# A change to a kernel

A Trainium2 kernel in raw Bass. Each change is traced through the code before it is run; then its result is given, and at the end why.

## The inputs

From the reference program:

~~~python
D_MODEL = 1024
BATCH = 1
SEQ = 256
DEPTH = 2
Q_BLOCK = 128
A_HEADS = 4
A_DH = 64
A_DV = 2 * A_DH
B_HEADS = 8
B_DH = 64
B_PATTERNS = ((128, 1), (512, 4), (2048, 16))
C_HEADS = 8
C_Q_RANK = 384
C_KV_RANK = 256
C_NOPE = 64
C_ROPE = 32
C_DV = 64
ROPE_THETA = 10000.0
N_BRANCHES = 3
BRANCH_WIDTH = A_HEADS * A_DV
MEM_TOKENS = 256
X_HEADS = 4
X_DH = 64
N_GROUPS = 4
EXPERTS_PER_GROUP = 8
N_EXPERTS = N_GROUPS * EXPERTS_PER_GROUP
TOP_K = 2
D_EXPERT = 512
EXPERT_BLOCK = 128
NORM_EPS = 1e-6
COL_SIZES = (A_HEADS * 2 * A_DH, A_HEADS * 2 * A_DH, A_HEADS * A_DV,
             B_HEADS * B_DH, B_HEADS * B_DH, B_HEADS * B_DH,
             C_Q_RANK, C_KV_RANK, C_ROPE, N_BRANCHES * D_MODEL)
IN_COLS = sum(COL_SIZES)
kernel_name = 'hybrid_gated_encoder_block'
_drawn_inputs = setup_inputs
def setup_inputs(seed: int = 0) -> dict:
    key = jax.random.key(seed)
    ks = jax.random.split(key, 32)
    f32 = jnp.float32
    def nrm(k, shape, scale):
        return jax.random.normal(k, shape, f32) * scale
    def gain(k, shape):
        return 1.0 + 0.05 * jax.random.normal(k, shape, f32)
    L, D = DEPTH, D_MODEL
    return {
        'x': nrm(ks[0], (BATCH, SEQ, D), 1.0),
        'mem': nrm(ks[1], (BATCH, MEM_TOKENS, D), 1.0),
        'positions': jnp.broadcast_to(jnp.arange(SEQ, dtype=jnp.int32), (BATCH, SEQ)),
        'mix_norm_g': gain(ks[2], (L, D)),
        'w_in': nrm(ks[3], (L, D, IN_COLS), D ** -0.5),
        'diff_lambda': nrm(ks[4], (L, 4, A_DH), 0.1),
        'diff_subln_g': gain(ks[5], (L, A_DV)),
        'mla_q_norm_g': gain(ks[6], (L, C_Q_RANK)),
        'w_uq': nrm(ks[7], (L, C_Q_RANK, C_HEADS * (C_NOPE + C_ROPE)), C_Q_RANK ** -0.5),
        'mla_kv_norm_g': gain(ks[8], (L, C_KV_RANK)),
        'w_ukv': nrm(ks[9], (L, C_KV_RANK, C_HEADS * (C_NOPE + C_DV)), C_KV_RANK ** -0.5),
        'w_branch': nrm(ks[10], (L, N_BRANCHES, BRANCH_WIDTH, D), BRANCH_WIDTH ** -0.5),
        'w_out': nrm(ks[11], (L, D, D), D ** -0.5),
        'cross_norm_g': gain(ks[12], (L, D)),
        'mem_norm_g': gain(ks[13], (L, D)),
        'w_xq': nrm(ks[14], (L, D, X_HEADS * X_DH), D ** -0.5),
        'w_xkv': nrm(ks[15], (L, D, 2 * X_HEADS * X_DH), D ** -0.5),
        'w_xo': nrm(ks[16], (L, X_HEADS * X_DH, D), (X_HEADS * X_DH) ** -0.5),
        'ffn_norm_g': gain(ks[17], (L, D)),
        'w_group': nrm(ks[18], (L, D, N_GROUPS), D ** -0.5),
        'b_group': nrm(ks[19], (L, N_GROUPS), 0.01),
        'w_router': nrm(ks[20], (L, D, N_EXPERTS), D ** -0.5),
        'b_router': nrm(ks[21], (L, N_EXPERTS), 0.01),
        'w1': nrm(ks[22], (L, N_EXPERTS, D, D_EXPERT), D ** -0.5),
        'w3': nrm(ks[23], (L, N_EXPERTS, D, D_EXPERT), D ** -0.5),
        'w2': nrm(ks[24], (L, N_EXPERTS, D_EXPERT, D), D_EXPERT ** -0.5),
        'final_norm_g': gain(ks[25], (D,)),
    }
def setup_inputs(seed=0):
    import zlib
    import numpy as np
    out = dict(_drawn_inputs(seed))
    spreads = {}
    factors = {'mla_q_norm_g': 3.007, 'mla_kv_norm_g': 2.775, 'cross_norm_g': 3.116, 'b_router': 2.749}
    for name, (base, spread) in spreads.items():
        noise = np.random.default_rng([zlib.crc32(name.encode()), seed]).standard_normal(out[name].shape)
        drawn = base * np.exp(spread * noise) if base else spread * noise
        out[name] = __import__('jax').numpy.asarray(drawn.astype(out[name].dtype))
    for name, factor in factors.items():
        out[name] = (out[name] * factor).astype(out[name].dtype)
    return out
~~~

## The kernel

This version passes the check below. Parts that the changes do not touch are left out, as marked.

~~~python
import math
from contextlib import ExitStack
import concourse.bass as bass
from concourse import mybir
F32 = mybir.dt.float32
I32 = mybir.dt.int32
U32 = mybir.dt.uint32
ALU = mybir.AluOpType
ACT = mybir.ActivationFunctionType
AX_X = mybir.AxisListType.X
P = 128
DEPTH, D, SEQ = 2, 1024, 256
KD = D // P
TT = SEQ // P
A_HEADS, A_DH, A_DV = 4, 64, 128
B_HEADS, B_DH = 8, 64
B_PATTERNS = ((128, 1), (512, 4), (2048, 16))
C_HEADS, C_NOPE, C_ROPE, C_DV = 8, 64, 32, 64
C_Q_RANK, C_KV_RANK = 384, 256
C_DH = C_NOPE + C_ROPE
ROPE_THETA = 10000.0
X_HEADS, X_DH = 4, 64
N_BRANCHES, WIDTH = 3, 512
N_GROUPS, PER_GROUP, N_EXPERTS, D_EXPERT = 4, 8, 32, 512
EPS = 1e-6
TWO_PI = (6.28125, 0.0019350051879882812, 3.0199159795e-07)
NORM_BANKS = (3, 4, 6, 7)
SUM_BANKS = (0, 1, 2, 5)
CROSS_BANKS = (0, 1, 3, 4)
END_BANKS = (5, 2, 0, 1)
ROW_BANKS = (5, 1)
TURN_BANKS = {(1, 0): ((3, 0), (4, 0), (6, 0), (7, 0)), (1, 1): ((0, 0), (2, 0), (0, 2), (2, 2)),
              (2, 0): ((6, 0), (7, 0), (0, 0), (5, 0)), (2, 1): ((1, 0), (7, 2), (0, 2), (5, 2))}
SETUP_ANGLES = 24
ROUTE_STEPS = 24
GROUP_COLS = 8
ROOT_STEPS, HALF_ROOT_STEPS = 10, 12
ROOT_START = 0x5F3759DF
FAR = -1e30
RING = 12
SLOT = 2048
CAP = 32
QUAD = 4
QUADS = N_EXPERTS // QUAD
PASSES = SEQ // CAP
NPB = 3
ROWS_IN, ROWS_OUT = SLOT // D_EXPERT, SLOT // D
CHECK = 4
MEM_SQUARES, MEM_ROOT, MEM_TURN, MEM_KEYS, MEM_VALUES = 2, 3, 5, 6, 7
OFF_AQ, OFF_AK, OFF_AV = 0, 512, 1024
OFF_BQ, OFF_BK, OFF_BV = 1536, 2048, 2560
OFF_CQ, OFF_CKR, OFF_GATE = 3072, 3712, 3744
C_ID, C_BEFORE, C_ONES, C_IOTA, C_GID, C_INV, C_LAM = 0, 128, 256, 384, 417, 449, 450
C_STRIP = 456
STRIP = SEQ + P
C_TURN = C_STRIP + B_HEADS * STRIP
N_CONST = C_TURN + 3 * P
def slopes(n):
    return [2.0 ** (-8.0 * i / n) for i in range(1, n + 1)]
def lam_init(layer):
    return 0.8 - 0.6 * math.exp(-0.3 * layer)
def shape_constants():
    import numpy as np
    c = np.zeros((P, N_CONST), np.float32)
    r = np.arange(P)
    c[:, C_ID:C_ID + P] = r[:, None] == r[None, :]
    c[:, C_BEFORE:C_BEFORE + P] = r[:, None] < r[None, :]
    c[:, C_ONES:C_ONES + P] = 1.0
    half, e = C_ROPE // 2, r % C_ROPE
    same = e[:, None] == e[None, :]
    swap = 1.0 * (e[:, None] == e[None, :] - half) - 1.0 * (e[:, None] == e[None, :] + half)
    strip = r[:, None] // C_ROPE == r[None, :] // C_ROPE
    c[:, C_TURN:] = np.concatenate([same, swap, swap * strip], axis=1)
    c[:, C_IOTA:C_IOTA + N_EXPERTS + 1] = np.arange(N_EXPERTS + 1)
    c[:, C_GID:C_GID + N_EXPERTS] = np.arange(N_EXPERTS) // PER_GROUP
    inv = np.float32(ROPE_THETA) ** (-np.arange(0, C_ROPE, 2, dtype=np.float32) / np.float32(C_ROPE))
    c[:, C_INV] = np.concatenate([inv, inv])[e]
    for layer in range(DEPTH):
        c[:, C_LAM + layer] = lam_init(layer)
        c[:, C_LAM + DEPTH + layer] = 1.0 - lam_init(layer)
    dist = np.abs(np.arange(STRIP)[None, :] - P - r[:, None])
    times = sum((dist % dil == 0) & (dist <= win // (2 * dil) * dil) for win, dil in B_PATTERNS)
    many = np.where(times > 0, np.log(np.maximum(times, 1)), FAR)
    for h, s in enumerate(slopes(B_HEADS)):
        c[:, C_STRIP + h * STRIP:C_STRIP + (h + 1) * STRIP] = many - s * dist
# ... lines 86 to 91 stand in the diff
EARLY_DOUBLES = ("aq", "ak", "av", "bq", "bk", "bv")
AQ, AK, AV, BQ, BK, BV = range(6)
GATES = [(_pair, _n) for _pair in range(4) for _n in range(N_BRANCHES)]
GATE_DOUBLES = [(2 * _i, 2 * _i + 1) for _i in range(6)]
T_BRANCH = {}
def gate_col(g):
    return OFF_GATE + GATES[g][1] * D + GATES[g][0] * 256
def add_double(low, high):
    DOUBLES.append(len(TURNS))
    TURNS.extend([("in", low), ("in", high), ("sums", 0), ("sums", 1)])
def add_gates(n):
    add_double(*[gate_col(g) for g in GATE_DOUBLES[n]])
def add_branches(pair):
    for n in range(N_BRANCHES):
        T_BRANCH[pair, n] = len(TURNS) + n // 2
    TURNS.extend([("branch01", pair), ("branch2", pair)])
for _at in (OFF_AQ, OFF_AK, OFF_AV, OFF_BQ, OFF_BK):
    add_double(_at, _at + 256)
T_C = len(TURNS)
TURNS += [("in", OFF_CQ), ("in", OFF_CQ + 256), ("in_last", 3584)]
add_double(OFF_BV, OFF_BV + 256)
T_UQ = len(TURNS)
TURNS += [("uq", 0), ("uq", 384), ("ukv", 0)]
add_gates(0)
add_gates(1)
add_branches(0)
add_gates(2)
add_branches(1)
add_gates(3)
add_gates(4)
add_branches(2)
add_gates(5)
add_branches(3)
ND = len(DOUBLES)
NE = len(EARLY_DOUBLES)
DOUBLE_BANKS = [(0, 2, 1), (5, 3, 5), (2, 4, 2), (6, 7, 6), (0, 1, 0), (1, 0, 1),
                (0, 1, 0), (1, 0, 1), (5, 6, 5), (2, 3, 2), (4, 5, 4), (7, 2, 7)]
# ... lines 129 to 139 stand in the diff
TURNS += [("out", (_half, _kg)) for _half in range(2) for _kg in range(2)]
EXTRA = 10
AHEAD = [KD + i for i in range(7)] + [2 * KD, 2 * KD + 1, KD - 1]
AGAIN, AGAIN_AT = [KD - 2, KD - 1], [4, 5]
EMPTY = -(len(TURNS) - EXTRA - len(AGAIN)) % RING
Q_BASE = len(TURNS) - EXTRA - len(AGAIN)
PER_QUAD = 2 * KD + 2 * (D_EXPERT // P)
PER_LAYER = Q_BASE + QUADS * PER_QUAD + EMPTY
assert PER_QUAD % RING == 0 and PER_LAYER % RING == 0
CUT = len(TURNS) + RING
CUT_COLS = ((0, 512, 1), (512, 1024, 2), (1024, 2048, QUAD))
JOBS = [(n, T_C + i, 1, e) for i, (n, e) in enumerate([("c0", "dve"), ("c1", "dve"), ("c2", "dve")])]
JOBS += [("kr", None, 0, "dve"), ("cs", None, 0, "act"),
         ("cq0", T_UQ, 0, "act"), ("cqr", T_UQ, 1, "act"), ("cq1", T_UQ + 1, 1, "act"),
         ("ck0", T_UQ + 2, 0, "act"), ("cr", None, 0, "dve"), ("ck1", T_UQ + 2, 0, "dve"),
         ("as0", None, 0, "act"), ("as1", None, 0, "act"),
         ("cv0", T_UQ + 2, 0, "dve"), ("cv1", T_UQ + 2, 1, "dve")]
JOB_NAMES = [j[0] for j in JOBS]
FILL = {4: ["c0"], 6: ["c1"], 7: ["c2"], 8: ["kr", "cs"], 12: ["cq0"], 13: ["cqr", "cq1"], 14: ["ck0", "cr"],
        15: ["ck1", "as0", "as1"], 16: ["cv0"], 17: ["cv1"]}
HALF_FILL = {3: "c0", 5: "c1"}
assert JOB_NAMES == [n for i in sorted(FILL) for n in FILL[i]]
A0, B0, C0, X0, NI = 0, 8, 16, 24, 28
PRODUCED = X0 // 2 + NI - X0
OUTS = 14
SQUARES, SQUARES_AT = 12, {1: 0, 2: 4, 3: 8}
TURNED, TURNED_AT = 12, (0, 4, 8)
COPIES, COPIES_AT, COPIES_DVE = 10, (0, 2, 6), 8
END_ROOT_STEPS = 6
ROOTS = 4 * HALF_ROOT_STEPS + 2 * END_ROOT_STEPS
ROOTS_AT = {n: 2 * (n - 1) * HALF_ROOT_STEPS for n in (1, 2, 3)}
def unit(i):
    return divmod(i, 2) if i < X0 else (X0 // 2 + (i - X0) % 2, (i - X0) // 2)
LAG_T, LAG_PV, LAG_OUT = 2, 3, 4
def count_before(kind, n):
    return sum(kind(j) for j in JOBS[:n + 1])
def bass_hybrid_encoder(nc, x_in, mem_in, pos_in, mix_norm_g, w_in, diff_lambda, diff_subln_g, mla_q_norm_g,
                        w_uq, mla_kv_norm_g, w_ukv, w_branch, w_out, cross_norm_g, mem_norm_g, w_xq, w_xkv,
                        w_xo, ffn_norm_g, w_group, b_group, w_router, b_router, w1, w3, w2, final_norm_g,
                        consts, out):
    ctx = ExitStack()
    with ctx:
        def sb(name, shape, dt=F32):
            return ctx.enter_context(nc.sbuf_tensor(name, shape, dt))
        def sem(name):
            return ctx.enter_context(nc.semaphore(name))
        ring = sb("ring", [P, RING, SLOT])
        con = sb("con", [P, C_STRIP])
        shared = sb("shared", [P, B_HEADS * STRIP + 5 * SEQ])
        strips = shared[:, 0:B_HEADS * STRIP]
        cT = shared[:, B_HEADS * STRIP:].rearrange("p (c n) -> p c n", n=SEQ)
        x = sb("x", [P, TT, D])
        h = sb("h", [P, TT, D])
        hT = sb("hT", [P, KD, SEQ])
        gain = sb("gain", [P, D])
        q0 = sb("q0", [P, KD, SEQ])
        k0 = sb("k0", [P, 4, 2 * SEQ])
        v0 = sb("v0", [P, TT, 512])
        q1 = sb("q1", [P, 4, SEQ])
        k1 = sb("k1", [P, 4, 2 * SEQ])
        v1 = sb("v1", [P, TT, 512])
        kx_wide = sb("kx_wide", [P, 2, 4 * SEQ])
        kx = kx_wide[:, 0, 0:2 * SEQ].rearrange("p (a n) -> p a n", a=2)
        ka, kb = (k[:, 0:2, :].rearrange("p a (b n) -> p (a b) n", n=SEQ) for k in (k0, k1))
        vx = sb("vx", [P, TT, 256])
        prob = sb("prob", [P, NPB, 2, SEQ])
        probT = sb("probT", [P, 2, 2, TT, P])
        oa = sb("oa", [P, 4, SEQ])
        wide = kx_wide[:, 1, :].rearrange("p (a n) -> p a n", a=4)
        dist = sb("dist", [P, TT, SEQ])
        ropes = sb("ropes", [P, 2, SEQ])
        small = sb("small", [P, 64])
        flag = sb("flag", [P, 1], I32)
        gcol = sb("gcol", [P, DEPTH, 6])
        xcol = sb("xcol", [P, 2, KD])
        mcol = sb("mcol", [P, KD])
        mixcol = small[:, 28:28 + KD]
        lamt = sb("lamt", [P, DEPTH])
        stat = sb("stat", [P, 16])
        root = sb("root", [P, 2 * TT, 5])
# ... lines 220 to 226 left out
        before = con[:, C_BEFORE:C_BEFORE + P]
# ... lines 228 to 368 left out
        def double_out(n):
            if n in (AV, BV):
# ... lines 371 to 380 left out
        def double_bank(n, part):
            b = DOUBLE_BANKS[n][{"p1": 0, "p2": 0, "p6": 1, "p7": 1, "p4": 1, "q5": 2, "q3": 2}[part]]
            return bank[b][:, 0:SEQ].rearrange("p (c n) -> p c n", n=P)
        def double_spare(n):
            a = cT[:, 4, :] if n == NE else k1[:, 3, 0:SEQ] if n == BV else wide[:, 2 + n % 2, :]
# ... lines 386 to 674 left out
        def _(act):
# ... lines 676 to 749 left out
            def copy_double(l, n, parts=PARTS):
                c11, c21, c12, c22 = double_out(n)
                s = double_scale(n)
                for part in parts_of(n):
                    if part not in parts or part not in copies_of(n):
                        continue
                    wait_double_made(act, l, n, part)
                    b = double_bank(n, part)
                    if part == "p1":
                        last = nc.scalar.activation(c21, b, ACT.Copy, scale=s)
                    elif part == "p6":
                        last = nc.scalar.activation(c12, b, ACT.Copy, scale=-s)
                    elif part == "p2":
                        last = nc.scalar.activation(c11, b, ACT.Tanh if n >= NE else ACT.Copy, scale=s)
                    elif part == "p7":
                        last = nc.scalar.activation(c22, b, ACT.Copy, scale=-s)
                    else:
                        if l * ND + n >= 2:
                            act.wait_ge(double_joined, (l * ND + n - 2) * DOUBLE_JOINED + 3)
                        if n == NE + 1:
                            act.wait_ge(ca_normed, l * 6 + 6)
                        last = nc.scalar.activation(double_spare(n), b, ACT.Copy, scale=s)
                    last.then_inc(double_copied, 1)
# ... lines 773 to 800 left out
                nc.scalar.activation(yexp[:, 0:512], bank[6][:, :], ACT.Copy).then_inc(S["y_act"], 1)
            def load_mem():
                for t in range(TT):
                    act.dma_start(memx[:, t, :], mem_in[0, t * P:(t + 1) * P, :]).then_inc(mem_tile_in[t], 16)
            load_mem()
            act.dma_start(wxk, w_xkv[0, :, 0:256].rearrange("(k p) n -> p k n", p=P)).then_inc(first_wxk_in, 16)
            act.dma_start(x[:, :, :], x_in[0].rearrange("(t p) n -> p t n", p=P)).then_inc(x_in_s, 16)
            act.wait_ge(setup_pool, 1)
            nc.scalar.activation(small[:, 63:64], stat[:, 8:9], ACT.Square)
            mem_squares(0)
            mem_copies(0)
            first_squares()
            mem_row(0)
            for l in range(DEPTH):
                copy_hT(l)
                copy_double(l, 0)
                copy_double(l, 1)
                if l == 0:
                    act.wait_ge(setup_dve, SETUP_ANGLES)
                    nc.scalar.activation(ropes[:, 0, :], angles[:, 0, :], ACT.Sin)
                    nc.scalar.activation(ropes[:, 1, :], angles[:, 1, :], ACT.Sin)
                    nc.scalar.activation(small[:, 4:8], small[:, 0:4], ACT.Exp).then_inc(setup_act, 1)
                copy_double(l, 2)
                copy_double(l, 3)
                def exps(i):
                    pb, m = i % NPB, mx[:, i % NPB, :]
                    act.wait_ge(maxed, l * NI + (i + 1))
                    plain = i >= C0
                    t = unit(i)[1]
                    if X0 <= i:
                        act.wait_ge(root_step, root_done(l, 1, t))
                    if i >= NPB:
                        act.wait_ge(probs_turned, l * NI + (i - NPB + 1))
                    for j in range(2):
                        src = score_banks(i)[:, j, :] if plain else prob[:, pb, j, :]
                        last = nc.scalar.activation(prob[:, pb, j, :], src, ACT.Exp, bias=m[:, j:j + 1],
                                                    scale=rstd(t) if i >= X0 else 1.0, accum_out=sm[:, pb, j:j + 1])
                    last.then_inc(exped, 1)
                def copy_probsT(i):
                    act.wait_ge(probs_turned, l * NI + (i + 1))
                    u, b = unit(i)
                    n = 1 if i < B0 else 2
                    src = turn_bank(i)[:, 0:n * 256].rearrange("p (j c n) -> p j c n", c=TT, n=P)
                    if i < X0:
                        if i == 2:
                            wait_gain_used(act, l)
                        if u >= 2:
                            act.wait_ge(pv_done, l * PRODUCED + (u - 1))
                        dst = unit_probsT(u)[:, 0:n, :, b * P:(b + 1) * P]
                    else:
                        act.wait_ge(pv_done, l * PRODUCED + (X0 // 2 - 1 if i < X0 + 2 else X0 // 2 + i - X0 - 1))
                        dst = probT[:, i % 2, :, :, :]
                    nc.scalar.activation(dst, src, ACT.Copy).then_inc(probsT_copied, 1)
                for i in range(X0 + LAG_OUT):
                    if LAG_T <= i < X0 + LAG_T:
                        copy_probsT(i - LAG_T)
                    if i == 8:
                        wait_copied(act, l, "c2")
                        nc.scalar.activation(c_squares[2], cT[:, 4, :], ACT.Square).then_inc(ca_squared, 1)
                    if i < X0:
                        exps(i)
                    if i == 5:
                        wait_copied(act, l, "c0")
                        nc.scalar.activation(c_squares[0], cT[:, 0:2, :], ACT.Square).then_inc(ca_squared, 1)
                    if i == 7:
                        wait_copied(act, l, "c1")
                        nc.scalar.activation(c_squares[1], cT[:, 2:4, :], ACT.Square).then_inc(ca_squared, 1)
                    if i == 12:
                        act.wait_ge(out_copied, l * OUTS + 4)
                        act.wait_ge(ca_normed, l * 6 + 5)
                        nc.scalar.activation(wide[:, :, :], oa[:, :, :], ACT.Square).then_inc(ca_squared, 1)
                    for name in FILL.get(i, []):
                        if JOBS[JOB_NAMES.index(name)][3] == "act" and name != "cs":
                            if name == "cq0":
                                wait_copied(act, l, "cs")
                            job(l, name)
                    if i == 15:
                        wait_copied(act, l, "as1")
                        nc.scalar.activation(wide[:, :, :], wide[:, :, :], ACT.Exp, scale=-0.5).then_inc(ca_rstd, 1)
                    if i == 9:
# ... lines 881 to 886 stand in the diff
                        tanh_double(l, NE)
                tanh_double(l, NE + 1)
                copy_double(l, NE + 2)
                tanh_double(l, NE + 2)
                copy_double(l, NE + 3)
                copy_double(l, NE + 4, PARTS[:3])
                tanh_double(l, NE + 3)
                copy_double(l, NE + 4, PARTS[3:])
                tanh_double(l, NE + 4)
                copy_double(l, NE + 5)
                tanh_double(l, NE + 5)
                act.wait_ge(xcol_in, 48 + l * 32)
                def cross_queries(t):
                    act.wait_ge(xq_made, l * 2 + (t + 1))
                    nc.scalar.activation(q1[:, 0:2, t * P:(t + 1) * P], banks[:, t:2 * t + 2:t + 1, 0:P],
                                         ACT.Copy, scale=X_DH ** -0.5).then_inc(qx_copied, 1)
                half_squares(l, 1, 0, 0, h[:, 0, 0:512])
                half_squares(l, 1, 0, 1, h[:, 0, 512:1024])
                half_copies(l, 1, 0, 0)
                half_copies(l, 1, 0, 1)
                half_squares(l, 1, 1, 0, h[:, 1, 0:512])
                cross_queries(0)
                exps(X0)
                half_copies(l, 1, 1, 0)
                exps(X0 + 1)
                half_squares(l, 1, 1, 1, h[:, 1, 512:1024])
                half_copies(l, 1, 1, 1)
                copy_probsT(X0)
                cross_queries(1)
                copy_probsT(X0 + 1)
                exps(X0 + 2)
                exps(X0 + 3)
                copy_probsT(X0 + 2)
                copy_probsT(X0 + 3)
                act.wait_ge(hT_dve, l * COPIES_DVE + COPIES_AT[2])
                half_squares(l, 2, 0, 0, v0[:, 0, :])
                half_squares(l, 2, 0, 1, v0[:, 1, :])
                half_copies(l, 2, 0, 0)
                half_copies(l, 2, 0, 1)
                act.wait_ge(squared, l * SQUARES + SQUARES_AT[2] + 2)
                half_squares(l, 2, 1, 0, v0[:, 0, :])
                half_copies(l, 2, 1, 0)
                half_squares(l, 2, 1, 1, v0[:, 1, :])
                half_copies(l, 2, 1, 1)
                for t in range(TT):
                    act.wait_ge(gained, l * 4 + (2 * t + 2))
                    act.wait_ge(root_step, root_done(l, 2, t))
                    nc.scalar.activation(h[:, t, :], h[:, t, :], ACT.Copy, scale=rstd(t)).then_inc(h_made, 1)
                act.wait_ge(route_ask, l + 1)
                for t in range(TT):
                    nc.scalar.activation(small[:, 16 + 4 * t:20 + 4 * t], logit[:, t, 0:N_GROUPS], ACT.Exp,
                                         bias=small[:, 10 + t:11 + t], accum_out=small[:, 24 + 2 * t:25 + 2 * t])
                    nc.scalar.activation(small[:, 25 + 2 * t:26 + 2 * t], top[:, t, 2, 1:2], ACT.Exp,
                                         bias=small[:, 12 + t:13 + t]).then_inc(route_exp, 1)
                S = main_r
                first = bank[0][:, :].rearrange("p (c n) -> p c n", c=4)
                act.wait_ge(first_gathered, l + 1)
                nc.scalar.activation(xt[:, 0:2, :], bank[5][:, 0:2 * P].rearrange("p (c n) -> p c n", c=2), ACT.Copy).then_inc(first_xt, 1)
                act.wait_ge(S["gathered"], l * (2 * QUADS) + 1)
                nc.scalar.activation(xt[:, 2:4, :], first[:, 2:4, :], ACT.Copy).then_inc(S["xt_act"], 1)
                for q in range(QUADS):
                    if q == 1 and l < DEPTH - 1:
                        act.wait_ge(slot_free, done_at(l, 0, 2 * KD - 1))
                        load_mem()
                    if q == MEM_SQUARES and l < DEPTH - 1:
                        mem_squares(l + 1)
                    if q == MEM_TURN and l < DEPTH - 1:
                        mem_copies(l + 1)
                    if q == MEM_KEYS and l < DEPTH - 1:
                        mem_row(l + 1)
                    if q == CHECK:
                        act.wait_ge(placed, l + 1)
                        plain(act)
                        over = act.value_load(flag[0:1, 0:1], min_val=0, max_val=1)
                        with act.If(over > 0):
                            with act.Fori(0, PASSES - 1) as p:
                                with act.Fori(0, QUADS) as mq:
                                    rd = act.snap(more) + p * QUADS + mq
                                    experts_round(more_r, lambda e: e.wait_ge(more_free, rd * PER_QUAD + (RING + KD)),
                                                  rd, False, True)
# ... lines 967 to 992 left out
        def _(dve):
# ... lines 994 to 1210 left out
            def join_double(l, n):
# ... lines 1212 to 1214 left out
                wait_double_copied(dve, l, n, "p6")
                nc.vector.tensor_tensor(c12, c12, c21, ALU.subtract).then_inc(double_joined, 1)
                wait_double_copied(dve, l, n, "p7")
                nc.vector.tensor_tensor(c22, c22, c21, ALU.subtract).then_inc(double_joined, 1)
                wait_double_copied(dve, l, n, "q5")
                dve.wait_ge(double_joined, done + 2)
                nc.vector.tensor_tensor(c22, c22, double_spare(n), ALU.add).then_inc(double_joined, 1)
                wait_double_made(dve, l, n, "p4")
                nc.vector.scalar_tensor_tensor(c21, double_bank(n, "p4"), s, c21, ALU.mult, ALU.add).then_inc(double_joined, 1)
                wait_double_made(dve, l, n, "q3")
                nc.vector.scalar_tensor_tensor(c12, double_bank(n, "q3"), s, c12, ALU.mult, ALU.add).then_inc(double_joined, 1)
# ... lines 1226 to 1350 left out
            for l in range(DEPTH):
# ... lines 1352 to 1370 left out
                for i in range(X0 + LAG_OUT + 1):
                    if i == 3:
                        join_double(l, BK)
                    if i == 12:
                        join_double(l, BV)
# ... lines 1376 to 1395 left out
                    if i in (1, 4, 5, 6):
                        sum_double(l, BV, (max(i - 3, 0),))
# ... lines 1398 to 1608 left out
        def _(pe):
# ... lines 1610 to 1651 left out
            def job(l, name, first=True, rest=True):
                n = JOB_NAMES.index(name)
                turn, frees = JOBS[n][1:3]
                if first:
                    if n < 2:
                        wait_double_joined(pe, l, BK)
                    elif name in ("cq0", "cqr"):
                        wait_double_joined(pe, l, BV)
# ... lines 1660 to 1729 left out
            def double(l, n, parts=PARTS):
# ... lines 1731 to 1734 left out
                by_token = n in (AV, BV)
# ... lines 1736 to 1755 left out
                for part in parts_of(n):
                    if part not in parts:
                        continue
                    if part == "p1":
# ... lines 1760 to 1763 left out
                    elif part == "p6":
# ... lines 1765 to 1768 left out
                    elif part == "p2":
                        wait_double_copied(pe, l, n, "p1")
                        last = product(bank[a], low[:, 4:8, :], a12, False)
                    elif part == "p7":
                        wait_double_copied(pe, l, n, "p6")
# ... lines 1774 to 1776 left out
                    elif part == "q5":
                        if c == a:
                            wait_double_copied(pe, l, n, "p2")
# ... lines 1780 to 1784 left out
                    elif part == "p4":
                        wait_double_copied(pe, l, n, "p7")
                        wait_sum(4)
                        last = product(bank[b], sums2[:, 4:8, :], a22, False)
                    else:
                        wait_double_copied(pe, l, n, "q5")
# ... lines 1791 to 1797 left out
            def wait_bank_free(l, n, b):
# ... lines 1799 to 1802 left out
                elif n == BV:
# ... lines 1804 to 1908 left out
            def products(l, u):
                pe.wait_ge(probsT_copied, l * NI + (2 * u + 2))
                if 2 * u == B0:
                    wait_double_joined(pe, l, BV)
# ... lines 1913 to 2294 left out
~~~

## The check

Each version is built for the chip and then run in the instruction-level simulator with its race detector on. The run must end, and the outputs must be finite and agree with the reference within bounds. A version can fail by a data race, a semaphore race, a deadlock, NaN or inf, wrong values, a read of memory that it has not written, or a refusal by the build. The simulator fills memory that was never written with NaN and refuses most reads of bytes that still belong to an earlier tile.

## Change 1, to the kernel above

~~~diff
--- before.py
+++ after.py
@@ -86,6 +86,7 @@
     return c
 SIDE_A, SIDE_B, SUM_LOW, SUM_HIGH = range(4)
 PARTS = ("p1", "p6", "p2", "p7", "q5", "p4", "q3")
+PARTS_BV = ("p1", "p2", "p6", "q5", "p7", "p4", "q3")
 FIRST_PARTS = ("p1", "q5", "p6", "p2", "p7", "q3", "p4")
 DOUBLE_MADE, DOUBLE_COPIED, DOUBLE_JOINED = 6, 5, 5
 TURNS, DOUBLES = [], []
@@ -129,11 +130,11 @@
 BRANCH_BANK = {(0, 0): 2, (0, 1): 3, (0, 2): 4, (1, 0): 7, (1, 1): 0, (1, 2): 1,
                (2, 0): 6, (2, 1): 0, (2, 2): 1, (3, 0): 3, (3, 1): 4, (3, 2): 5}
 PIECES = {0: (BK, ("p1", "p6", "p2")), 1: (BK, ("p7", "q5")), 2: (BK, ("p4", "q3")),
-          9: (BV, ("p1",)), 10: (BV, ("p6", "p2", "p7")), 11: (BV, ("q5", "p4", "q3")),
+          9: (BV, ("p1", "p2")), 10: (BV, ("p6", "q5", "p7")), 11: (BV, ("p4", "q3")),
           18: (NE, ("p1",)), 19: (NE, ("p6", "p2")), 20: (NE, ("p7", "q5")), 21: (NE, ("p4", "q3")),
           22: (NE + 1, ("p1", "p6")), 23: (NE + 1, ("p2", "p7")), 24: (NE + 1, ("q5", "p4")), 25: (NE + 1, ("q3",))}
 def parts_of(n):
-    return PARTS if n else FIRST_PARTS
+    return PARTS_BV if n == BV else PARTS if n else FIRST_PARTS
 def copies_of(n):
     return [part for part in parts_of(n) if part not in ("q3", "p4")]
 T_OUT = len(TURNS)
@@ -881,6 +882,7 @@
                         copy_double(l, BV, ("p1",))
                         wait_double_joined(act, l, BK)
                         job(l, "cs")
+                        copy_double(l, BV, ("p2",))
                     elif i in PIECES:
                         copy_double(l, *PIECES[i])
                     if i == 24:
~~~

### Trace

1. Hunks in order.
 - Hunk 1 adds `PARTS_BV = ("p1", "p2", "p6", "q5", "p7", "p4", "q3")`.
 - Hunk 2 changes the BV rows of `PIECES`: 9 now has p1 and p2, 10 has p6, q5 and p7, 11 has p4 and q3. `parts_of(BV)` returns the new tuple, and `copies_of(BV)` becomes p1, p2, p6, q5, p7.
 - Hunk 3 adds `copy_double(l, BV, ("p2",))` on ACT at i == 9, after `job(l, "cs")`.
 - Touched: PSUM banks 1 and 0, since `DOUBLE_BANKS[5] = (1, 0, 1)`; `double_made` and `double_copied`; BV's c11, c12, c21, c22; and the spare `k1[:, 3, 0:SEQ]`.

2. Does ACT still copy each part once, in the new order? The ACT chain is `if i == 9: ... elif i in PIECES`, so row 9 is not read there by ACT.
 - At i=9 it copies p1, then cs, then p2. At i=10 the loop over `parts_of(n)` yields p6, q5, p7. At i=11, p4 and q3 are not in `copies_of`, so nothing is copied.
 - Five increments result, matching `DOUBLE_COPIED` = 5, in the order of `copies_of(BV)`.
 - Without hunk 3, p2 would never be copied.

3. Banks: p1 and p2 use bank 1, p6, p7 and p4 use bank 0, q5 and q3 use bank 1. Can PE write a bank that ACT is reading?
 - p2 on bank 1 has `wait_double_copied(pe, l, n, "p1")`.
 - q5 on bank 1: c == a, so `wait_double_copied(pe, l, n, "p2")` applies.
 - p7 on bank 0 waits for the p6 copy, p4 waits for p7, and q3 on bank 1 waits for q5.
 - p6 is the first entry to bank 0 under either order; its lines are left out.
 - Every reuse is closed by a wait naming the part, and of the new neighbours p2→p6 and q5→p7 sit in different banks.

4. Accumulation: `product(bank[a], low[:, 4:8, :], a12, False)` adds p2 onto p1 in bank 1. In the new order nothing else writes bank 1 between p1 and p2, and q5 starts only once p2 is copied. In bank 0 the sequence is still p6, p7, p4; the interleaved q5 lies in another bank, so a bit clear over bank 1 leaves bank 0's partial sum alone. The Trainium skill's PSUM page gives the zero region as one bank times the written quadrants.

5. Can PE and ACT wait on each other? If PE walks `PIECES` (its call sites are left out), the middle trip runs as follows.
 - i=9: PE makes p1, ACT copies it, PE makes p2. ACT passes the BK join (DVE at i == 3), runs cs, and copies p2.
 - i=10: PE makes p6; q5 needs the p2 copy from i=9; p7 needs the p6 copy, which ACT issues first at i=10.
 - i=11: p4 and q3 need copies already issued at i=10.
 ACT never waits for a part whose PE predecessor needs a later ACT copy.

6. Is the q5 copy at i=10 held up by its extra wait? For l=0, n=5 it needs `double_joined` >= (5-2)*5+3 = 18, inside double 3's join. BK's join at i == 3 comes after that. For l=1 it is (12+3)*5+3 = 78, the same place one layer on. Satisfied.

7. DVE join at i == 12 waits p6, p7, q5 in that order.
 - If the left-out helpers index by `copies_of`, the counts within BV are 3, 5, 4; the q5 wait then passes at once.
 - c12 − c21 needs p1 and p6, both within the first three copies. Waiting for p7 covers all five, p2 into c11 among them.
 - p4 and q3 stay last, so the DVE reads of PSUM keep their order.
 - The helper must follow `parts_of`; `FIRST_PARTS` already gives double 0 a different order, though that does not display the helper's lines.

8. Are weight slots released in a different order? The printed products show p1 and p2 paired on `low` and p4 on `sums2[:, 4:8]`. p2 still precedes q5, which still precedes p4, then q3; the moved parts cross only p6 and p7. Release lines are left out. The sums for BV are issued by DVE at i = 1, 4, 5, 6, before trip 9, so an earlier q5 does not wait for a later sum.

9. The earlier writes: c11 now lands at i=9, the same trip in which p1 already wrote BV's c21. The spare `k1[:, 3, 0:SEQ]` is written at i=10 instead of 11. `kb` covers only `k1[:, 0:2, :]`, so B's keys are not hit; C's key jobs stand at i = 14 and 15. Where `c_squares` and kr live is left out, so a last reader near i=10 cannot be excluded.

10. Weighing: no fault is found in the printed lines. The riskiest new access is q5's write to bank 1 before p7, closed by `if c == a: wait_double_copied(pe, l, n, "p2")`. The residual risk is a race on the spare or a hard-coded PE piece. A pass is forecast.

Verdict before the run: it passes the check (chance of passing: 79 in 100).

### Result

The version passed the check. It also gave the right result on a Trainium2 chip.

## Why change 1 passed

A near version deadlocked:

~~~text
DeadlockException: Deadlock detected!
simulate(): machine quiescent with 6 timeline(s) still parked — deadlock:
  Core 0: ACT waits for PE, PE waits for ACT.
  The program has branches, so an instruction said to be still to come may never run.
  Core 0: ACT is stuck at I-1840 (EventSemaphore, just before kernel.py:854): probs_turned (Sem180) is 10 and must be >= 11. PE I-6230 (Matmult, kernel.py:1908) would add 1, but comes 16 instructions after I-6210, where PE is stuck; 45 more instructions would add to it.
[cut]
~~~

From that version to this one:

~~~diff
--- before.py
+++ after.py
@@ -883,4 +883,5 @@
                         wait_double_joined(act, l, BK)
                         job(l, "cs")
+                        copy_double(l, BV, ("p2",))
                     elif i in PIECES:
                         copy_double(l, *PIECES[i])
~~~

The weak point is that ACT never reads row 9 of `PIECES`: its chain is `if i == 9: ... elif i in PIECES`. The row's ("p1", "p2") therefore needs a matching hand-written call. The added `copy_double(l, BV, ("p2",))`, placed after `job(l, "cs")`, supplies it. ACT then makes five `double_copied` increments in `copies_of(BV)` order, matching `DOUBLE_COPIED` = 5.

The near version lacks that line, so only four increments come: p1, p6, q5, p7. If the left-out helper counts by position (likely), q5's wait for p2 was met by p6's increment and p7's wait by q5's. p4's wait for p7, the fifth, could never be met. PE would park there, at I-6210 (likely; the message does not name that wait).

ACT needs nothing from p4, so it went on to i = 12, where `copy_probsT(10)` waits for `probs_turned` of 11 and finds 10. The Matmult that would add 1, I-6230, stands behind PE's stuck instruction.

The rule comes from the code: every part whose copy another engine awaits must be copied once, in the order the waits count. The message shows the cycle. Bank reuse holds by the named waits, such as the p2 wait under `if c == a:`.

The trace in hindsight. The forecast was right. Step 2 decided it: it saw that ACT bypasses row 9, and said "Without hunk 3, p2 would never be copied", which the near run bears out.

Step 8 is false in "The printed products show p1 and p2 paired on `low`": only p2's product is printed with `low[:, 4:8, :]`; p1's lines are left out.

The other numbers recount: waits 18 and 78, copy positions 3, 5 and 4 for p6, p7 and q5.

Steps 5 and 7 rested on left-out PE call sites and wait helpers, and step 9 left the spare's last reader open. The pass settles these doubts for the simulator, and the chip run gave the right result.

To carry over. When a schedule table gains an entry, check each engine for a branch that bypasses the table at that index, and count that every part whose copy is awaited is still copied once and in the order its waits count.
